# Two-layer transformer trunk with three attention kinds and routed experts

A Trainium2 kernel in raw Bass, and a series of changes to it. Each change is traced through the code, then its result is given.

The kernel keeps the activations of 256 tokens in `xs` and runs `DEPTH` = 2 layers, each engine having its own instruction stream with a `Fori` over layers. In each layer the tensor engine transposes `xs` into PSUM banks `pb`, the copies into `xT` apply the norm columns of `ln_col`, and `xT` is then multiplied with weight units that the sync engine streams through an eight-slot `ring`. Attention steps fill and drain the four `pb` banks in a fixed order; after a second transposition the router assigns tokens, which are sorted through `x_sorted`, passed through 16 experts in windows of 128 slots, and gathered back from `y_sorted`. Order between engines and DMAs comes from explicit semaphores, most of whose targets grow by a fixed amount per layer, with initial credits raised before the loops.

## The inputs

The reference program's inputs, by name, type and shape:

~~~text
x: float32 [1, 256, 2048]
w_in: float32 [2, 2048, 5960]
w_kv_up: float32 [2, 256, 1536]
kv_norm_g: float32 [2, 256]
ret_gn_g: float32 [2, 512]
w_o: float32 [2, 2048, 2048]
ln1_g: float32 [2, 2048]
ln1_b: float32 [2, 2048]
w_router: float32 [2048, 16]
w_gate: float32 [2, 16, 2048, 512]
w_up: float32 [2, 16, 2048, 512]
w_down: float32 [2, 16, 512, 2048]
ln2_g: float32 [2, 2048]
ln2_b: float32 [2, 2048]
~~~

## The kernel

This version passes the check below. Parts that the changes do not touch are left out, as marked.

~~~python
from contextlib import ExitStack
import concourse.bass as bass
from concourse import mybir
F32 = mybir.dt.float32
I32 = mybir.dt.int32
U32 = mybir.dt.uint32
ALU = mybir.AluOpType
ACT = mybir.ActivationFunctionType
AX_X = mybir.AxisListType.X
P = 128
D_MODEL, SEQ, DEPTH = 2048, 256, 2
TILES = SEQ // P
HEAD_DIM = 128
SB_HEADS, RET_HEADS, DSA_HEADS = 6, 4, 6
KV_RANK, IDX_HEADS, IDX_DIM = 256, 8, 64
TOPK = min(256, SEQ // 4)
N_EXPERTS, N_GROUPS, D_FF = 16, 4, 512
PER_GROUP = N_EXPERTS // N_GROUPS
LN_EPS, RMS_EPS, GN_EPS = 1e-5, 1e-6, 1e-6
ALPHA = (2 * DEPTH) ** 0.25
SCALE = HEAD_DIM ** -0.5
IDX_SCALE = IDX_DIM ** -0.5 * IDX_HEADS ** -0.5
NEG = -1.0e30
TAKEN = -3.0e38
C_SBQ = 0
C_SBK = C_SBQ + SB_HEADS * HEAD_DIM
C_SBV = C_SBK + SB_HEADS * HEAD_DIM
C_RQ = C_SBV + SB_HEADS * HEAD_DIM
C_RK = C_RQ + RET_HEADS * HEAD_DIM
C_RV = C_RK + RET_HEADS * HEAD_DIM
C_RG = C_RV + RET_HEADS * HEAD_DIM
C_DQ = C_RG + RET_HEADS * HEAD_DIM
C_CKV = C_DQ + DSA_HEADS * HEAD_DIM
C_QI = C_CKV + KV_RANK
C_KI = C_QI + IDX_HEADS * IDX_DIM
C_W = C_KI + IDX_DIM
D_IN = C_W + IDX_HEADS
KT = D_MODEL // P
NW = 512
KU = 4
CHUNK_UNITS = KT // KU
RING = 8
CHUNKS = [10, 11, 9, 8, 0, 1, 2, 5, 6, 4, 7, 3]
WO_CHUNKS = D_MODEL // NW
IN_UNITS = len(CHUNKS) * CHUNK_UNITS
WO_UNITS = WO_CHUNKS * CHUNK_UNITS
EXPERT_UNITS = 3 * CHUNK_UNITS
MOE = IN_UNITS + WO_UNITS
SLOTS = P
ROWS = 2 * SEQ
COUNTS = 4 * N_EXPERTS + 2
OVER_W, OVER_X, OVER_PE, OVER_ACT, OVER_DVE, OVER_LINK = 16 * EXPERT_UNITS, 32, 10, 6, 5, 3
RT_END = 5 * D_MODEL + 8 * TILES * N_EXPERTS
PAIRS = N_EXPERTS // 2 - 1
PAIR_UNITS = 2 * EXPERT_UNITS
LAYER_UNITS = IN_UNITS + WO_UNITS + N_EXPERTS * EXPERT_UNITS
LAYER_TURNS = LAYER_UNITS // RING
FRONT_0 = MOE
FRONT_ODD = FRONT_0 + 2 * CHUNK_UNITS
BACK_EVEN = FRONT_ODD + 2 * CHUNK_UNITS
FRONT_EVEN = BACK_EVEN + CHUNK_UNITS
BACK_ODD = FRONT_EVEN + 2 * CHUNK_UNITS
LAST = PAIRS * PAIR_UNITS
BACK_LAST = BACK_EVEN + LAST + CHUNK_UNITS
TRI = 3 * P
MOST_OVERS = DEPTH * (ROWS // (SLOTS + 1))
T_ID = 0
T_SUM = T_ID + P
T_NONE = T_SUM + P
T_STRICT = T_NONE + P
T_NSTRICT = T_STRICT + P
T_CAUSAL = T_NSTRICT + P
T_DECAY = T_CAUSAL + P
T_COS = T_DECAY + RET_HEADS * TRI
T_SIN = T_COS + TILES * HEAD_DIM
T_RANK = T_SIN + TILES * HEAD_DIM
T_COLS = T_RANK + N_EXPERTS
T_SLOT = T_COLS
T_ALL = T_SLOT + SLOTS
WO_ORDER = [(n, q) for n in (0, 1) for q in (0, 3)] + [(n, q) for n in (0, 1) for q in (1, 2)]
WO_ORDER += [(n, q) for n in range(2, WO_CHUNKS) for q in (0, 3, 1, 2)]
def width(n):
    return min(NW, D_IN - n * NW)
# ... lines 84 to 134 left out
STEPS = plan()
DRAIN = {"qiT": "act", "ckvT": "dve", "kiT": "act", "idx": "act", "kv": "act", "dqT": "dve", "log": "dve",
         "pT": "act", "out": "dve", "sbT": "act", "z": "dve", "arg": "act", "sbo": "act", "rT": "dve",
         "rs": "dve", "ro": "dve", "ryT": "dve"}
FILLS = [s for s in STEPS if s[0] in DRAIN]
FILL_AT = {s: n for n, s in enumerate(FILLS)}
BANKS = 4
def reads(kind, h):
    return {"idx": [("qiT", h // 4), ("kiT", 0)], "kv": [("ckvT", 0)], "log": [("kv", h), ("dqT", h)],
            "out": [("pT", h)], "z": [("sbT", h)], "arg": [("sbT", h)], "rs": [("rT", h)],
            "sbo": [("arg", h)], "ro": [("rs", h)]}.get(kind, [])
DRAINS = {e: sum(DRAIN[s[0]] == e for s in FILLS) for e in ("act", "dve")}
DRAIN_AT = {s: sum(DRAIN[r[0]] == DRAIN[s[0]] for r in FILLS[:n + 1]) for n, s in enumerate(FILLS)}
ACT_LINKS = 16
DVE_LINKS = 164
POOL_LINKS = 7
XT_FILLS = TILES * KT // 4
NORMS = 4
(N_CKV, N_RET, N_LN1, N_LN2) = range(NORMS)
def trunk(nc, x, w_in, w_kv_up, kv_norm_g, ret_gn_g, w_o, ln1_g, ln1_b, w_router,
          w_gate, w_up, w_down, in_g, in_b, ln_cols, tables, out):
    with ExitStack() as ctx:
        def sb(name, *shape):
            return ctx.enter_context(nc.sbuf_tensor(name, [P, *shape], F32))
        def sem(name):
            return ctx.enter_context(nc.semaphore(name))
# ... lines 161 to 185 left out
        place = ctx.enter_context(nc.sbuf_tensor("place", [P, 2 * TILES], U32))
        overs = sb("overs", 1)
        counts = ctx.enter_context(nc.sbuf_tensor("counts", [P, COUNTS], I32))
# ... lines 189 to 202 left out
        hot = proj[:, RT_END + SLOTS:RT_END + (1 + TILES) * SLOTS].rearrange(
            "p (t s) -> p t s", t=TILES)
        yb = [yT[:, i * KT // 2:(i + 1) * KT // 2, :].rearrange("p k s -> p (k s)") for i in range(2)]
        pp = [ctx.enter_context(nc.psum_tensor(f"pp{i}", [P, NW], F32)) for i in range(4)]
        pb = [ctx.enter_context(nc.psum_tensor(f"pb{i}", [P, NW], F32)) for i in range(BANKS)]
        consts_in = sem("consts_in")
        x_in = [sem(f"x_in{t}") for t in range(TILES)]
        slot_in = sem("slot_in")
        hot_ready = sem("hot_ready")
        layer_in = sem("layer_in")
        lnp_in = sem("lnp_in")
        unit_in = [sem(f"unit_in{i}") for i in range(RING)]
        slots_free = sem("slots_free")
        xt_filled = sem("xt_filled")
        xt_copied = sem("xt_copied")
        chunk_out = sem("chunk_out")
        filled = sem("filled")
        act_drained = sem("act_drained")
        dve_drained = sem("dve_drained")
        ckvn_ready = sem("ckvn_ready")
        rel_ready = sem("rel_ready")
# ... lines 224 to 269 left out
        def freed(l, unit):
            return l * LAYER_UNITS + (RING + unit + 1)
        def wait_drained(eng, l, *steps):
            for which, semaphore in (("act", act_drained), ("dve", dve_drained)):
                at = [DRAIN_AT[s] for s in steps if DRAIN[s[0]] == which]
                if at:
                    eng.wait_ge(semaphore, l * DRAINS[which] + max(at))
        def wait_filled(eng, l, step):
            eng.wait_ge(filled, l * len(FILLS) + FILL_AT[step] + 1)
        def bank(step):
            return pb[FILL_AT[step] % BANKS]
        def wait_apart(eng, semaphore, value):
            eng.wait_ge(semaphore, value)
            eng.sem_inc(waited, 1)
        def col(c, t, n=P):
            return pr[:, t, c:c + n]
        def kvn(r):
            return cols(C_CKV + r * P)
        def cols(c):
            return pr[:, :, c:c + P]
        x_sorted = nc.dram_tensor("x_sorted", (ROWS + SLOTS, D_MODEL), F32, kind="Internal").ap()
        y_sorted = nc.dram_tensor("y_sorted", (ROWS + SLOTS, D_MODEL), F32, kind="Internal").ap()
        def window(eng, e, table):
            return eng.value_load(counts[0:1, bass.ds(e + table * N_EXPERTS, 1)], min_val=0, max_val=ROWS)
        def tokens(eng, e):
            return eng.value_load(counts[0:1, bass.ds(e + N_EXPERTS, 1)], min_val=0, max_val=SEQ)
        def overs_before(eng, e):
            return eng.value_load(counts[0:1, bass.ds(e + 3 * N_EXPERTS, 1)], min_val=0, max_val=MOST_OVERS)
        def most_tokens(eng):
            return eng.value_load(counts[0:1, COUNTS - 2:COUNTS - 1], min_val=0, max_val=SEQ)
        block = ctx.enter_context(nc.Block())
        @block.sync
        def _(sp):
            sp.sem_inc(over_x, 16)
            with sp.Fori(0, DEPTH) as l:
                g = 0
                def unit(src, dst, base, g):
                    if g % RING == 0:
                        wait_apart(sp, slots_free, base + g + 1)
                    else:
                        sp.wait_ge(slots_free, base + g + 1)
                    sp.dma_start(dst, src).then_inc(unit_in[g % RING], 16)
                for n in CHUNKS:
                    for q in range(CHUNK_UNITS):
# ... lines 314 to 317 left out
                for n, q in WO_ORDER:
# ... lines 319 to 321 left out
                    g += 1
                def front(e, u, pair):
                    for i, w in enumerate((w_gate, w_up)):
                        for q in range(CHUNK_UNITS):
                            src = w[bass.ds(l * N_EXPERTS + e, 1), q * KU * P:(q + 1) * KU * P, :]
                            unit(src.rearrange("a (k p) n -> p (a k) n", p=P), ring[:, u % RING, :, :],
                                 l * LAYER_UNITS + pair * PAIR_UNITS, u)
                            u += 1
                def back(e, u, pair):
                    for c in range(WO_CHUNKS):
                        src = w_down[bass.ds(l * N_EXPERTS + e, 1), :, c * NW:(c + 1) * NW]
                        unit(src.rearrange("a (k p) n -> p (a k) n", p=P), ring[:, u % RING, :, :],
                             l * LAYER_UNITS + pair * PAIR_UNITS, u)
                        u += 1
# ... lines 336 to 343 left out
                back(N_EXPERTS - 1, BACK_LAST, 0)
                wait_apart(sp, routed, l + 1)
                most = most_tokens(sp)
                with sp.If(most > SLOTS):
                    wait_apart(sp, slots_free, (l + 1) * LAYER_UNITS + RING)
                    wait_apart(sp, y_out, (l + 1) * (16 * N_EXPERTS) + 32)
                    with sp.Fori(0, N_EXPERTS) as e:
                        n = tokens(sp, e)
                        with sp.If(n > SLOTS):
                            m = overs_before(sp, e)
                            first = window(sp, e, 2)
                            sp.dma_start(xg[0], x_sorted[bass.ds(first, SLOTS), :]).then_inc(over_x, 16)
                            for i, w in enumerate((w_gate, w_up)):
                                for q in range(CHUNK_UNITS):
                                    src = w[bass.ds(l * N_EXPERTS + e, 1), q * KU * P:(q + 1) * KU * P, :]
                                    sp.dma_start(ring[:, i * CHUNK_UNITS + q, :, :],
                                                 src.rearrange("a (k p) n -> p (a k) n", p=P)).then_inc(over_w, 16)
                            wait_apart(sp, over_pe, m * OVER_PE + 5)
                            for q in range(CHUNK_UNITS):
                                src = w_down[bass.ds(l * N_EXPERTS + e, 1), q * P:(q + 1) * P, :]
                                sp.dma_start(ring[:, q, :, :].rearrange("p k n -> p (k n)"),
                                             src.rearrange("a p n -> p (a n)")).then_inc(over_w, 16)
                            wait_apart(sp, over_dve, (m + 1) * OVER_DVE)
                            sp.dma_start(y_sorted[bass.ds(first, SLOTS), :], yb[0]).then_inc(over_x, 16)
                            wait_apart(sp, over_w, (m + 1) * OVER_W)
                            wait_apart(sp, over_x, (m + 1) * OVER_X + 16)
            for t in range(TILES):
                sp.wait_ge(scaled, DEPTH * 2 * TILES + t + 1)
                sp.dma_start(out[0, t * P:(t + 1) * P, :], xs[:, t, :]).then_inc(out_done, 16)
            sp.wait_ge(out_done, 16 * TILES)
            sp.wait_ge(cols_in, 16 * (DEPTH + 1))
        @block.gpsimd
        def _(pool):
            links = [0]
            pool.wait_ge(consts_in, 32)
            for table in (x_sorted, y_sorted):
                pool.dma_start(table[ROWS:ROWS + SLOTS, :], x[0, 0:SLOTS, :]).then_inc(y_out, 16)
            pool.wait_ge(y_out, 32)
            with pool.Fori(0, DEPTH) as l:
                def link(ins):
                    links[0] += 1
                    ins.then_inc(pool_link, 1)
                    pool.wait_ge(pool_link, l * POOL_LINKS + links[0])
# ... lines 387 to 394 left out
                        def table(first, n):
                            return tab[:, first:first + n].unsqueeze(1).broadcast_to([P, RET_HEADS, n])
# ... lines 397 to 407 left out
                for t in range(TILES):
                    for c in range(2):
                        pool.indirect_dma_start(
                            x_sorted, bass.IndirectOffsetOnAxis(ap=place[:, c * TILES + t:c * TILES + t + 1], axis=0),
                            xs[:, t, :], None).then_inc(sorted_out, 16)
                wait_apart(pool, sorted_out, (l + 1) * 64)
                def load(e, par):
                    first = window(pool, e, 0)
                    wait_apart(pool, xw_filled, (l * N_EXPERTS + e) * 4)
                    pool.dma_start(xg[par], x_sorted[bass.ds(first, SLOTS), :]).then_inc(xg_in[par], 16)
                def store(e, par):
                    first = window(pool, e, 0)
                    n = l * N_EXPERTS + e
                    wait_apart(pool, y_copied, n * 4 + 6)
                    wait_apart(pool, y_out, n * 16 + 32)
                    pool.dma_start(y_sorted[bass.ds(first, SLOTS), :], yb[par]).then_inc(y_out, 16)
# ... lines 424 to 436 left out
                for t in range(TILES):
                    for c in range(2):
                        pool.indirect_dma_start(
                            (xg, yb)[t][c], None, y_sorted,
                            bass.IndirectOffsetOnAxis(ap=place[:, c * TILES + t:c * TILES + t + 1], axis=0)).then_inc(
                                back_in[2 * t + c], 16)
            assert links[0] == POOL_LINKS, links
        @block.scalar
        def _(act):
            act.dma_start(ident, tables[:, T_ID:T_ID + P]).then_inc(ident_in, 16)
            for t in range(TILES):
                act.dma_start(xs[:, t, :], x[0, t * P:(t + 1) * P, :]).then_inc(x_in[t], 16)
            act.dma_start(ln_col[:, :, :], ln_cols[0]).then_inc(cols_in, 16)
            act.dma_start(tab[:, P:T_COLS], tables[:, P:T_COLS]).then_inc(consts_in, 16)
            act.dma_start(wr[:, :, :], w_router.rearrange("(k p) e -> p k e", p=P)).then_inc(consts_in, 16)
            act.dma_start(ln_g, in_g[0:1].broadcast_to([P, D_MODEL])).then_inc(lnp_in, 16)
            act.dma_start(ln_b, in_b[0:1].broadcast_to([P, D_MODEL])).then_inc(lnp_in, 16)
            act.sem_inc(hT_ready, 1)
            act.sem_inc(xw_copied, 1)
            links = [0]
            with act.Fori(0, DEPTH) as l:
                def link(ins):
                    links[0] += 1
                    ins.then_inc(act_link, 1)
                    act.wait_ge(act_link, l * ACT_LINKS + links[0])
                def root(which, n):
                    act.wait_ge(var_ready, l * NORMS + which + 1)
                    link(act.activation(rstd[:, 0:n], var[:, 0:n], ACT.Ln))
                    act.activation(rstd[:, 0:n], rstd[:, 0:n], ACT.Exp, scale=-0.5).then_inc(root_ready, 1)
                def copy_xT(i):
                    act.wait_ge(cols_in, l * 16 + 16)
                    for f in range(XT_FILLS):
                        t, k = f // (KT // 4), f % (KT // 4) * 4
                        act.wait_ge(xt_filled, l * (2 * XT_FILLS) + (i * XT_FILLS + f + 1))
                        for j in range(4):
                            last = act.activation(xT[:, k + j, t * P:(t + 1) * P], pb[f % BANKS][:, j * P:(j + 1) * P],
                                                  ACT.Identity, scale=ln_col[:, 2 * i, k + j:k + j + 1],
                                                  bias=ln_col[:, 2 * i + 1, k + j:k + j + 1])
                        last.then_inc(xt_copied, 1)
                act.wait_ge(xt_filled, l * (2 * XT_FILLS) + 1)
                act.dma_start(kvup[:, :, :],
                              w_kv_up[bass.ds(l, 1)].rearrange("a (r p) n -> p (a r) n", p=P)).then_inc(layer_in, 16)
                act.dma_start(kvg_col[:, :],
                              kv_norm_g[bass.ds(l, 1)].rearrange("a p r -> (a p) r")).then_inc(layer_in, 16)
                act.dma_start(gn_col[:, :],
                              ret_gn_g[bass.ds(l, 1)].rearrange("a p h -> (a p) h")).then_inc(layer_in, 16)
                copy_xT(0)
                for kind, h in STEPS:
# ... lines 485 to 526 left out
                    elif kind == "z":
                        wait_filled(act, l, step)
                        link(act.activation(sba[:, h, :], bank(step)[:, 0:TRI], ACT.Abs))
                        link(act.activation(sba[:, h, :], sba[:, h, :], ACT.Exp, scale=-1.0))
                        act.activation(sba[:, h, :], sba[:, h, :], ACT.Ln, bias=1.0).then_inc(ln_ready, 1)
                    elif kind == "arg":
                        wait_filled(act, l, step)
# ... lines 534 to 537 left out
                    elif kind == "gn":
                        act.wait_ge(chunk_out, l * len(CHUNKS) + 11)
                        act.wait_ge(rot_ready, l + 1)
                        act.activation(sig_g, pr[:, :, C_RG:C_RG + RET_HEADS * P], ACT.Exp,
                                       scale=-1.0).then_inc(gexp_ready, 1)
                        root(N_RET, TILES * RET_HEADS)
                act.wait_ge(dve_drained, (l + 1) * DRAINS["dve"])
# ... lines 545 to 547 left out
                act.dma_start(slot, tables[:, T_SLOT:T_SLOT + SLOTS]).then_inc(slot_in, 16)
                root(N_LN1, TILES)
                copy_xT(1)
                act.wait_ge(scaled, l * (2 * TILES) + 2 * TILES)
                act.dma_start(ln_g, in_g[bass.ds(l + 1, 1)].broadcast_to([P, D_MODEL])).then_inc(lnp_in, 16)
                act.dma_start(ln_b, in_b[bass.ds(l + 1, 1)].broadcast_to([P, D_MODEL])).then_inc(lnp_in, 16)
                act.wait_ge(xt_copied, (l + 1) * (2 * XT_FILLS))
                act.dma_start(ln_col[:, :, :], ln_cols[bass.ds(l + 1, 1)].rearrange("a p i k -> p (a i) k")).then_inc(
                    cols_in, 16)
                act.wait_ge(rmax_ready, l + 1)
                act.activation(rt[:, 1], rt[:, 0], ACT.Exp).then_inc(rexp_ready, 1)
                def copy_window(e, par):
                    for f in range(4):
                        act.wait_ge(xw_filled, (l * N_EXPERTS + e) * 4 + (f + 5))
                        act.activation(xT[:, 4 * f:4 * f + 4, par * P:(par + 1) * P],
                                       pb[3][:, :].rearrange("p (k s) -> p k s", k=4), ACT.Copy).then_inc(xw_copied, 1)
                def front(e, par, u, pair, more=True):
                    if more:
                        copy_window(e + 1, 1 - par)
                    n = l * N_EXPERTS + e
                    act.wait_ge(slots_free, l * LAYER_UNITS + pair * PAIR_UNITS + (RING + u + CHUNK_UNITS))
                    act.wait_ge(hT_filled, n + 1)
                    act.activation(sg[par], pp[2 * par][:, :], ACT.Exp, scale=-1.0).then_inc(gate_exp, 1)
                def back(e, par):
                    act.wait_ge(hT_filled, l * N_EXPERTS + e + 3)
                    act.activation(hT[par], pb[0][:, :], ACT.Copy).then_inc(hT_ready, 1)
                copy_window(0, 0)
                front(0, 0, FRONT_0, 0)
                with act.Fori(0, PAIRS) as pair:
                    back(pair * 2, 0)
                    front(pair * 2 + 1, 1, FRONT_ODD, pair)
                    back(pair * 2 + 1, 1)
                    front(pair * 2 + 2, 0, FRONT_EVEN, pair)
                back(N_EXPERTS - 2, 0)
                front(N_EXPERTS - 1, 1, FRONT_ODD + LAST, 0, more=False)
                back(N_EXPERTS - 1, 1)
                wait_apart(act, routed, l + 1)
                most = most_tokens(act)
                with act.If(most > SLOTS):
                    with act.Fori(0, N_EXPERTS) as e:
                        n = tokens(act, e)
                        with act.If(n > SLOTS):
# ... lines 590 to 595 left out
                            act.wait_ge(over_pe, m * OVER_PE + 5)
                            act.activation(sg[0], pp[0][:, :], ACT.Exp, scale=-1.0).then_inc(over_act, 1)
                            act.wait_ge(over_pe, m * OVER_PE + 6)
                            act.activation(hT[0], pb[0][:, :], ACT.Copy).then_inc(over_act, 1)
                root(N_LN2, TILES)
            assert links[0] == ACT_LINKS, links
        @block.tensor
        def _(pe):
# ... lines 604 to 608 left out
            with pe.Fori(0, DEPTH) as l:
                def transpose_x(i):
                    for f in range(XT_FILLS):
                        t, k = f // (KT // 4), f % (KT // 4) * 4
                        if k == 0:
                            pe.wait_ge(normed, l * (2 * TILES) + (i * TILES + t + 1))
                            if i == 0:
                                pe.wait_ge(x_in[t], 16)
                        if f >= BANKS:
                            pe.wait_ge(xt_copied, l * (2 * XT_FILLS) + (i * XT_FILLS + f - BANKS + 1))
                        for j in range(4):
                            last = pe.transpose(pb[f % BANKS][:, j * P:(j + 1) * P],
                                                xs[:, t, (k + j) * P:(k + j + 1) * P], ident)
                        last.then_inc(xt_filled, 1)
                def project_out(u):
                    n, q = WO_ORDER[u]
                    if n >= 2 and q == 0:
                        pe.wait_ge(mix_added, l * WO_CHUNKS + n - 1)
                    i = (IN_UNITS + u) % RING
                    pe.wait_ge(unit_in[i], l * (16 * LAYER_TURNS) + 16 * ((IN_UNITS + u) // RING + 1))
                    for t in range(TILES):
                        for kk in range(KU):
                            last = mm(pp[2 * (n % 2) + t][:, :], yT[:, q * KU + kk, t * P:(t + 1) * P],
                                      ring[:, i, kk, :], start=(q == 0 and kk == 0), stop=(q == 2 and kk == KU - 1))
                    last.then_inc(slots_free, 1)
                transpose_x(0)
                pe.wait_ge(consts_in, 32)
                pe.wait_ge(xt_copied, l * (2 * XT_FILLS) + XT_FILLS)
                for kind, h in STEPS:
                    step = (kind, h)
                    if kind in DRAIN:
                        f = FILL_AT[step]
                        wait_drained(pe, l, *FILLS[max(f - BANKS, 0):max(f - BANKS + 1, 0)], *reads(kind, h))
                        b = bank(step)
                    if kind == "proj":
# ... lines 644 to 676 left out
                    elif kind == "idx":
                        r = slice(IDX_DIM * (h % 2), IDX_DIM * (h % 2) + IDX_DIM)
                        c = C_QI + (h // 2) * P
                        mm(b[:, 0:P], pr[r, 0, c:c + P], dkv[r, 1, 0:P], start=True, stop=True)
                        mm(b[:, P:TRI], pr[r, 1, c:c + P], dkv[r, 1, 0:SEQ], start=True, stop=True).then_inc(filled, 1)
                    elif kind == "kv":
                        pe.wait_ge(layer_in, l * 48 + 48)
# ... lines 684 to 696 left out
                    elif kind == "log":
                        q = cols(C_DQ + h * P)
                        mm(b[:, 0:P], q[:, 0, :], dkv[:, h % 2, 0:P], start=True, stop=True)
                        mm(b[:, P:TRI], q[:, 1, :], dkv[:, h % 2, 0:SEQ], start=True, stop=True).then_inc(filled, 1)
                    elif kind == "pT":
                        pe.wait_ge(p_ready, l * DSA_HEADS + h + 1)
# ... lines 703 to 705 left out
                    elif kind == "out":
                        mm(b[:, 0:P], dkv[:, h % 2, 2 * P:3 * P], dp[:, h % 2, 0:P], start=True, stop=True)
                        mm(b[:, P:SEQ], dkv[:, h % 2, 2 * P:3 * P], dp[:, h % 2, P:SEQ], start=True, stop=False)
                        mm(b[:, P:SEQ], dkv[:, h % 2, 3 * P:4 * P], dp[:, h % 2, SEQ:TRI],
                           start=False, stop=True).then_inc(filled, 1)
                    elif kind in ("sbT", "rT"):
                        if kind == "sbT":
# ... lines 713 to 734 left out
                    elif kind == "sbo":
# ... lines 736 to 738 left out
                        mm(b[:, P:SEQ], col(C_SBV + h * P, 1), sba[:, h, SEQ:TRI], start=False,
                           stop=True).then_inc(filled, 1)
                    elif kind == "ro":
                        pe.wait_ge(chunk_out, l * len(CHUNKS) + 11)
# ... lines 743 to 745 left out
                        mm(b[:, P:SEQ], a[:, SEQ:TRI], col(C_RV + h * P, 1), start=False,
                           stop=True).then_inc(filled, 1)
                    elif kind == "ryT":
                        pe.wait_ge(gn_ready, l + 1)
                        for j in range(4):
                            last = pe.transpose(b[:, j * P:(j + 1) * P],
                                                ro[:, j % 2, (2 * h + j // 2) * P:(2 * h + j // 2 + 1) * P], ident)
                        last.then_inc(filled, 1)
                transpose_x(1)
                pe.wait_ge(xt_copied, (l + 1) * (2 * XT_FILLS))
                for t in range(TILES):
                    for k in range(KT):
                        last = mm(pb[1][:, t * N_EXPERTS:(t + 1) * N_EXPERTS], xT[:, k, t * P:(t + 1) * P], wr[:, k, :],
                                  start=(k == 0), stop=(k == KT - 1))
                last.then_inc(route_filled, 1)
                pe.wait_ge(chosen, l + 1)
                b = pb[2]
                mm(b[:, 0:N_EXPERTS], tab[:, T_STRICT:T_STRICT + P], rt[:, 2, 0, :], start=True, stop=True)
                mm(b[:, N_EXPERTS:2 * N_EXPERTS], tab[:, T_STRICT:T_STRICT + P], rt[:, 2, 1, :], start=True, stop=True)
                mm(b[:, 2 * N_EXPERTS:3 * N_EXPERTS], tab[:, T_NONE:T_NONE + P], rt[:, 2, 0, :], start=True, stop=True)
# ... lines 766 to 769 left out
                def window_part(e, par, f):
                    n = l * N_EXPERTS + e
                    if f == 0:
                        pe.wait_ge(xg_in[par], landed(e, par))
                    pe.wait_ge(xw_copied, n * 4 + (f + 1))
                    for j in range(4):
                        k = 4 * f + j
                        last = pe.transpose(pb[3][:, j * P:(j + 1) * P], xg[par][:, k * P:(k + 1) * P], ident)
                    last.then_inc(xw_filled, 1)
                def landed(e, par):
                    if par:
                        return l * (16 * N_EXPERTS // 2) + (e - 1) * 8 + 16
                    return l * (16 * (N_EXPERTS // 2 - 1)) + e * 8
                def wait_unit(u, pair):
                    pe.wait_ge(unit_in[u % RING], l * (16 * LAYER_TURNS) + pair * (16 * PAIR_UNITS // RING)
                               + 16 * (u // RING + 1))
                def front(e, par, u, pair, more=True):
                    n = l * N_EXPERTS + e
                    pe.wait_ge(xw_copied, n * 4 + 5)
                    pe.wait_ge(h_ready, n + 1)
                    for w in range(2):
                        for q in range(CHUNK_UNITS):
                            wait_unit(u, pair)
                            for kk in range(KU):
                                k = q * KU + kk
                                last = mm(pp[2 * par + w][:, :], xT[:, k, par * P:(par + 1) * P],
                                          ring[:, u % RING, kk, :], start=(k == 0), stop=(k == KT - 1))
                            last.then_inc(slots_free, 1)
                            u += 1
                            if w == 0 and more:
                                window_part(e + 1, 1 - par, q)
                def turn(e, par):
                    n = l * N_EXPERTS + e
                    pe.wait_ge(h_ready, n + 3)
                    pe.wait_ge(hT_ready, n + 1)
                    for k in range(4):
                        last = pe.transpose(pb[0][:, k * P:(k + 1) * P], sg[par][:, k * P:(k + 1) * P], ident)
                    last.then_inc(hT_filled, 1)
                def back(e, par, u, pair):
                    n = l * N_EXPERTS + e
                    pe.wait_ge(hT_ready, n + 2)
                    for c in range(WO_CHUNKS):
                        pe.wait_ge(y_copied, n * 4 + (c + 1))
                        wait_unit(u + c, pair)
                        for k in range(KU):
                            last = mm(pb[1 + c % 2][:, :], hT[par][:, k * P:(k + 1) * P],
                                      ring[:, (u + c) % RING, k, :], start=(k == 0), stop=(k == KU - 1))
                        last.then_inc(slots_free, 1)
# ... lines 818 to 842 left out
                with pe.If(most > SLOTS):
                    with pe.Fori(0, N_EXPERTS) as e:
                        many = tokens(pe, e)
                        with pe.If(many > SLOTS):
# ... lines 847 to 868 left out
                            for c in range(4):
                                if c >= 2:
                                    pe.wait_ge(over_dve, m * OVER_DVE + c)
                                for k in range(4):
                                    wd = ring[:, k, :, :].rearrange("p k n -> p (k n)")
                                    last = mm(pb[1 + c % 2][:, :], hT[0][:, k * P:(k + 1) * P],
                                              wd[:, c * NW:(c + 1) * NW], start=(k == 0), stop=(k == 3))
                                last.then_inc(over_pe, 1)
        @block.vector
        def _(dve):
            links = [0]
            dve.wait_ge(consts_in, 32)
            for t in range(TILES):
                dve.wait_ge(x_in[t], 16)
            dve.sem_inc(h_ready, 2)
            dve.memset(overs[:, :], 0.0)
            dve.sem_inc(y_copied, 2)
            dve.sem_inc(normed, TILES)
            with dve.Fori(0, DEPTH) as l:
                def link(ins, alone=False):
                    links[0] += 1
                    ins.then_inc(dve_link, 1)
                    if alone:
                        wait_apart(dve, dve_link, l * DVE_LINKS + links[0])
                    else:
                        dve.wait_ge(dve_link, l * DVE_LINKS + links[0])
                def ask_root(n, variance, eps):
                    dve.tensor_scalar(var[:, 0:n], variance, eps, None, ALU.add).then_inc(var_ready, 1)
                def take_root(which, n):
                    dve.wait_ge(root_ready, l * NORMS + which + 1)
                    link(dve.tensor_tensor(nt[:, 0:n], rstd[:, 0:n], rstd[:, 0:n], ALU.mult))
                    link(dve.tensor_tensor(nt[:, 0:n], nt[:, 0:n], var[:, 0:n], ALU.mult))
                    link(dve.tensor_scalar(nt[:, 0:n], nt[:, 0:n], -0.5, 1.5, ALU.mult, ALU.add))
                    link(dve.tensor_tensor(rstd[:, 0:n], rstd[:, 0:n], nt[:, 0:n], ALU.mult))
                def layer_norm(which):
                    for t in range(TILES):
                        last = dve.bn_aggr(mv[:, t, :], st[:, t, :, :].rearrange("p a b -> p (a b)"))
                    link(last)
                    ask_root(TILES, mv[:, 0:TILES, 1], LN_EPS)
                    take_root(which, TILES)
                    for t in range(TILES):
                        dve.tensor_scalar(xs[:, t, :], xs[:, t, :], mv[:, t, 0:1], rstd[:, t:t + 1],
                                          ALU.subtract, ALU.mult).then_inc(normed, 1)
                def scale(i):
                    dve.wait_ge(lnp_in, l * 64 + 16 * i + 32)
                    dve.wait_ge(normed, l * (2 * TILES) + (i + TILES))
                    for t in range(TILES):
                        dve.wait_ge(xt_filled, l * (2 * XT_FILLS) + (i // 2 * XT_FILLS + (t + 1) * KT // 4))
                        link(dve.tensor_tensor(xs[:, t, :], xs[:, t, :], ln_g, ALU.mult))
                        last = dve.tensor_tensor(xs[:, t, :], xs[:, t, :], ln_b, ALU.add)
                        last.then_inc(scaled, 1)
                    dve.wait_ge(scaled, l * (2 * TILES) + (i + TILES))
                scale(0)
                for kind, h in STEPS:
                    step = (kind, h)
# ... lines 924 to 976 left out
                    elif kind == "log":
                        wait_filled(dve, l, step)
                        dve.scalar_tensor_tensor(dp[:, h % 2, :], bank(step)[:, 0:TRI], SCALE, sel[:, :],
                                                 ALU.mult, ALU.add).then_inc(dve_drained, 1)
                        wait_drained(dve, l, step)
                        for t, (a, b) in enumerate(((0, P), (P, TRI))):
# ... lines 983 to 994 left out
                    elif kind == "z":
                        dve.wait_ge(ln_ready, l * SB_HEADS + h + 1)
                        dve.scalar_tensor_tensor(sba[:, h, :], bank(step)[:, 0:TRI], 0.0, sba[:, h, :],
                                                 ALU.max, ALU.add).then_inc(dve_drained, 1)
                        wait_drained(dve, l, step)
                        diag = sba[:, h, :].rearrange("p (b j) -> p b j", b=3)[:, 0:3:2, :]
# ... lines 1001 to 1069 left out
                def part(v, i):
                    return v[:, :, i * N_GROUPS:(i + 1) * N_GROUPS]
# ... lines 1072 to 1083 left out
                def best(value, order, mask, n, tmp):
                    def over(v):
                        return v.unsqueeze(2).broadcast_to([P, TILES, n])
                    link(dve.tensor_reduce(nt[:, 0:2], value, AX_X, ALU.max))
                    link(dve.tensor_tensor(mask, value, over(nt[:, 0:2]), ALU.is_equal))
                    link(dve.tensor_tensor(mask, mask, order, ALU.mult))
                    link(dve.tensor_reduce(nt[:, 2:4], mask, AX_X, ALU.max))
                    link(dve.tensor_tensor(mask, mask, over(nt[:, 2:4]), ALU.is_equal))
# ... lines 1092 to 1105 left out
                link(dve.tensor_tensor(wts[:, 1, :], nt[:, 0:2], nt[:, 2:4], ALU.mult))
                dve.tensor_tensor(c1, m1, m2, ALU.add).then_inc(chosen, 1)
                dve.wait_ge(counted, l + 1)
                cn = rt[:, 3:5].rearrange("p i t e -> p (i t e)")
                def part16(i):
                    return cn[:, i * N_EXPERTS:(i + 1) * N_EXPERTS]
# ... lines 1112 to 1142 left out
                dve.tensor_copy(counts[:, COUNTS - 1:COUNTS], overs[:, :]).then_inc(routed, 1)
                def front(e, par, u, pair):
                    n = l * N_EXPERTS + e
                    dve.wait_ge(gate_exp, n + 1)
                    dve.tensor_scalar(sg[par], sg[par], 1.0, None, ALU.add).then_inc(moe_link, 1)
                    dve.wait_ge(moe_link, n * 3 + 1)
                    dve.reciprocal(sg[par], sg[par]).then_inc(moe_link, 1)
                    dve.wait_ge(moe_link, n * 3 + 2)
                    dve.tensor_tensor(sg[par], sg[par], pp[2 * par][:, :], ALU.mult).then_inc(moe_link, 1)
                    dve.wait_ge(moe_link, n * 3 + 3)
                    dve.wait_ge(slots_free, l * LAYER_UNITS + pair * PAIR_UNITS + (RING + u + 2 * CHUNK_UNITS))
                    dve.tensor_tensor(sg[par], sg[par], pp[2 * par + 1][:, :], ALU.mult).then_inc(h_ready, 1)
                def back(e, par, u, pair):
                    n = l * N_EXPERTS + e
                    dve.wait_ge(y_out, n * 16 + 16)
                    for c in range(4):
                        dve.wait_ge(slots_free, l * LAYER_UNITS + pair * PAIR_UNITS + (RING + u + c + 1))
                        dve.tensor_copy(yb[par][:, c * NW:(c + 1) * NW], pb[1 + c % 2][:, :]).then_inc(y_copied, 1)
                front(0, 0, FRONT_0, 0)
                dve.wait_ge(sorted_out, (l + 1) * 64)
                dve.wait_ge(xw_filled, l * (4 * N_EXPERTS) + 8)
                link(dve.tensor_scalar(xs[:, :, :], xs[:, :, :], ALPHA, None, ALU.mult), alone=True)
                with dve.Fori(0, PAIRS) as pair:
                    front(pair * 2 + 1, 1, FRONT_ODD, pair)
                    back(pair * 2, 0, BACK_EVEN, pair)
                    front(pair * 2 + 2, 0, FRONT_EVEN, pair)
                    back(pair * 2 + 1, 1, BACK_ODD, pair)
                front(N_EXPERTS - 1, 1, FRONT_ODD + LAST, 0)
                back(N_EXPERTS - 2, 0, BACK_EVEN + LAST, 0)
                back(N_EXPERTS - 1, 1, BACK_LAST, 0)
                most = most_tokens(dve)
                with dve.If(most > SLOTS):
                    with dve.Fori(0, N_EXPERTS) as e:
                        many = tokens(dve, e)
                        with dve.If(many > SLOTS):
                            m = overs_before(dve, e)
                            dve.wait_ge(over_act, m * OVER_ACT + 5)
                            dve.tensor_scalar(sg[0], sg[0], 1.0, None, ALU.add).then_inc(over_link, 1)
                            dve.wait_ge(over_link, m * OVER_LINK + 1)
                            dve.reciprocal(sg[0], sg[0]).then_inc(over_link, 1)
# ... lines 1183 to 1186 left out
                            for c in range(4):
                                dve.wait_ge(over_pe, m * OVER_PE + (c + 7))
                                dve.tensor_copy(yb[0][:, c * NW:(c + 1) * NW], pb[1 + c % 2][:, :]).then_inc(over_dve, 1)
                for t in range(TILES):
                    for c in range(2):
# ... lines 1192 to 1198 left out
            assert links[0] == DVE_LINKS, links
            dve.wait_ge(lnp_in, DEPTH * 64 + 32)
            dve.wait_ge(normed, DEPTH * 2 * TILES + TILES)
            for t in range(TILES):
                dve.tensor_tensor(xs[:, t, :], xs[:, t, :], ln_g, ALU.mult).then_inc(dve_link, 1)
                dve.wait_ge(dve_link, DEPTH * DVE_LINKS + t + 1)
                dve.tensor_tensor(xs[:, t, :], xs[:, t, :], ln_b, ALU.add).then_inc(scaled, 1)
def constants():
    import numpy as np
# ... lines 1208 to 1231 left out
INPUTS = ["x", "w_in", "w_kv_up", "kv_norm_g", "ret_gn_g", "w_o", "ln1_g", "ln1_b", "w_router",
          "w_gate", "w_up", "w_down"]
def norms(inputs):
    import numpy as np
    n = np.full((1, D_MODEL), 0, inputs["ln2_g"].dtype)
    in_g = np.concatenate([np.ones_like(n), inputs["ln2_g"]])
    in_b = np.concatenate([n, inputs["ln2_b"]])
    first = [np.concatenate([inputs[k], n]) for k in ("ln1_g", "ln1_b")]
    cols = np.stack([a.reshape(DEPTH + 1, KT, P).transpose(0, 2, 1) for a in (in_g, in_b, *first)], 2)
    return {"in_g": in_g, "in_b": in_b, "ln_cols": np.ascontiguousarray(cols)}
def kernel(**inputs):
# ... lines 1243 to 1248 left out
    for name in INPUTS + list(laid):
# ... lines 1250 to 1255 left out
        args[name] = nc.dram_tensor(f"in_{name}", a.shape, F32, kind="ExternalInput").ap()
    args["out"] = nc.dram_tensor("result", (1, SEQ, D_MODEL), F32, kind="ExternalOutput").ap()
# ... lines 1258 to 1261 left out
~~~

## The check

Each version is built for the chip and then run in the instruction-level simulator with its race detector on. The run must end, and the outputs must be finite and agree with the reference within bounds. A version can fail by a data race (a PSUM bank conflict among them), a semaphore race, a deadlock, NaN or inf, wrong values, a read of memory that it has not written, or a refusal by the build. The simulator fills memory that was never written with NaN and refuses most reads of bytes that still belong to an earlier tile.

## Change 1, to the kernel above

~~~diff
--- before.py
+++ after.py
@@ -206,7 +206,7 @@
         pp = [ctx.enter_context(nc.psum_tensor(f"pp{i}", [P, NW], F32)) for i in range(4)]
         pb = [ctx.enter_context(nc.psum_tensor(f"pb{i}", [P, NW], F32)) for i in range(BANKS)]
         consts_in = sem("consts_in")
-        x_in = [sem(f"x_in{t}") for t in range(TILES)]
+        x_in = sem("x_in")
         slot_in = sem("slot_in")
         hot_ready = sem("hot_ready")
         layer_in = sem("layer_in")
@@ -445,7 +445,7 @@
         def _(act):
             act.dma_start(ident, tables[:, T_ID:T_ID + P]).then_inc(ident_in, 16)
             for t in range(TILES):
-                act.dma_start(xs[:, t, :], x[0, t * P:(t + 1) * P, :]).then_inc(x_in[t], 16)
+                act.dma_start(xs[:, t, :], x[0, t * P:(t + 1) * P, :]).then_inc(x_in, 16)
             act.dma_start(ln_col[:, :, :], ln_cols[0]).then_inc(cols_in, 16)
             act.dma_start(tab[:, P:T_COLS], tables[:, P:T_COLS]).then_inc(consts_in, 16)
             act.dma_start(wr[:, :, :], w_router.rearrange("(k p) e -> p k e", p=P)).then_inc(consts_in, 16)
@@ -613,7 +613,7 @@
                         if k == 0:
                             pe.wait_ge(normed, l * (2 * TILES) + (i * TILES + t + 1))
                             if i == 0:
-                                pe.wait_ge(x_in[t], 16)
+                                pe.wait_ge(x_in, 16 * (t + 1))
                         if f >= BANKS:
                             pe.wait_ge(xt_copied, l * (2 * XT_FILLS) + (i * XT_FILLS + f - BANKS + 1))
                         for j in range(4):
@@ -878,8 +878,7 @@
         def _(dve):
             links = [0]
             dve.wait_ge(consts_in, 32)
-            for t in range(TILES):
-                dve.wait_ge(x_in[t], 16)
+            dve.wait_ge(x_in, 16 * TILES)
             dve.sem_inc(h_ready, 2)
             dve.memset(overs[:, :], 0.0)
             dve.sem_inc(y_copied, 2)
~~~

The two per-tile semaphores `x_in[t]` become one `x_in` that both loads of `xs` raise, with the tensor engine waiting for `16 * (t + 1)` and the vector engine for `16 * TILES`. Two things are to be checked: whether each transpose in `transpose_x(0)` starts only after its own tile of `xs` has landed, and whether the vector engine raises `normed` only after both loads are complete.

`act` issues the two loads of `xs[:, t, :]` one after the other, and each adds 16 to `x_in`. For tile 0 the tensor engine's `pe.wait_ge(x_in, 16 * (t + 1))` asks for 16. The Trainium skill, page "DMA: Bandwidth & Descriptors", says that the 16 comes from engines that finish independently and that two DMAs in flight can fill one count together, so 16 alone does not prove that tile 0 has landed. The wait on `normed` just before it asks for `t + 1` in layer 0, and the transposes stand behind both waits. The order therefore rests on what raises `normed`.

The vector engine raises it from 0 to 2 with `dve.sem_inc(normed, TILES)`. Ahead of that line stands `dve.wait_ge(x_in, 16 * TILES)`, which asks for 32. Each load gives 16 and no more, so 32 is reached only when both loads are whole. The later increments of `normed` come from `layer_norm`, further on in the same program. Both tiles have landed before the first transpose starts, and in layer 1 `x_in` simply stays at 32.

Verdict: it passes the check.

Result: the version passed the check.

## Change 2, on top of change 1

~~~diff
--- before.py
+++ after.py
@@ -371,7 +371,6 @@
                 sp.wait_ge(scaled, DEPTH * 2 * TILES + t + 1)
                 sp.dma_start(out[0, t * P:(t + 1) * P, :], xs[:, t, :]).then_inc(out_done, 16)
             sp.wait_ge(out_done, 16 * TILES)
-            sp.wait_ge(cols_in, 16 * (DEPTH + 1))
         @block.gpsimd
         def _(pool):
             links = [0]
~~~

The sync engine's closing wait for `cols_in` at `16 * (DEPTH + 1)` is removed, so its program ends with the wait for `out_done`. Two things are to be checked: whether every load that raises `cols_in` is still in the copies in `copy_xT` preceded by its own wait, and whether the `ln_col` load issued in the last layer is known to be complete before the kernel ends.

`act` adds 16 to `cols_in` for `ln_cols[0]` before its loop, and 16 in each layer for `ln_cols[bass.ds(l + 1, 1)]`. With `DEPTH` = 2 that makes three loads, with totals 16, 32 and 48. `copy_xT` opens with `act.wait_ge(cols_in, l * 16 + 16)`, which is 16 in layer 0 and 32 in layer 1. Each next load is issued after `copy_xT(1)` of the current layer, so the counts do not mix. Rows 0 and 1 are awaited before they are read.

The pass with `l` = 1 issues the load of row 2, which takes `cols_in` from 32 to 48. The loop then ends, so `copy_xT` never runs with a target of 48. `sp` now finishes on `sp.wait_ge(out_done, 16 * TILES)`, which counts the two stores of `out` and not this load.

The program ends with the increment to 48 awaited by no engine, a semaphore race on `cols_in`. Row 2 feeds no copy, so the values in `out` would be unharmed on a chip; what is broken is the check's rule.

Verdict: it fails with a semaphore race.

Result: the version failed with a semaphore race.

~~~text
SemaphoreRace: The program ends on core 0 but no engine of the core is ordered after these semaphore increments. Wait for each on core 0 before the program ends (a plain Pool drain also waits for Pool's own DMAs):
  semaphore $138 cols_in: Activation (I-2027) (incremented it to 48)
~~~

## Change 3, to the kernel above

This one passes the check and is taken as given; a later change starts from it.

~~~diff
--- before.py
+++ after.py
@@ -572,7 +572,8 @@
                     act.wait_ge(hT_filled, l * N_EXPERTS + e + 3)
                     act.activation(hT[par], pb[0][:, :], ACT.Copy).then_inc(hT_ready, 1)
                 copy_window(0, 0)
-                front(0, 0, FRONT_0, 0)
+                front(0, 0, FRONT_0, 0, more=False)
+                copy_window(1, 1)
                 with act.Fori(0, PAIRS) as pair:
                     back(pair * 2, 0)
                     front(pair * 2 + 1, 1, FRONT_ODD, pair)
~~~

## Change 4, on top of change 3

~~~diff
--- before.py
+++ after.py
@@ -214,7 +214,8 @@
         unit_in = [sem(f"unit_in{i}") for i in range(RING)]
         slots_free = sem("slots_free")
         xt_filled = sem("xt_filled")
-        xt_copied = sem("xt_copied")
+        xt_act = sem("xt_act")
+        xt_dve = sem("xt_dve")
         chunk_out = sem("chunk_out")
         filled = sem("filled")
         act_drained = sem("act_drained")
@@ -287,6 +288,10 @@
             return cols(C_CKV + r * P)
         def cols(c):
             return pr[:, :, c:c + P]
+        def xT_parts(i, f):
+            t, k = f // (KT // 4), f % (KT // 4) * 4
+            return [(xT[:, k + j, t * P:(t + 1) * P], pb[f % BANKS][:, j * P:(j + 1) * P],
+                     ln_col[:, 2 * i, k + j:k + j + 1], ln_col[:, 2 * i + 1, k + j:k + j + 1]) for j in range(4)]
         x_sorted = nc.dram_tensor("x_sorted", (ROWS + SLOTS, D_MODEL), F32, kind="Internal").ap()
         y_sorted = nc.dram_tensor("y_sorted", (ROWS + SLOTS, D_MODEL), F32, kind="Internal").ap()
         def window(eng, e, table):
@@ -443,10 +448,10 @@
             assert links[0] == POOL_LINKS, links
         @block.scalar
         def _(act):
+            act.dma_start(ln_col[:, :, :], ln_cols[0]).then_inc(cols_in, 16)
             act.dma_start(ident, tables[:, T_ID:T_ID + P]).then_inc(ident_in, 16)
             for t in range(TILES):
                 act.dma_start(xs[:, t, :], x[0, t * P:(t + 1) * P, :]).then_inc(x_in[t], 16)
-            act.dma_start(ln_col[:, :, :], ln_cols[0]).then_inc(cols_in, 16)
             act.dma_start(tab[:, P:T_COLS], tables[:, P:T_COLS]).then_inc(consts_in, 16)
             act.dma_start(wr[:, :, :], w_router.rearrange("(k p) e -> p k e", p=P)).then_inc(consts_in, 16)
             act.dma_start(ln_g, in_g[0:1].broadcast_to([P, D_MODEL])).then_inc(lnp_in, 16)
@@ -465,14 +470,11 @@
                     act.activation(rstd[:, 0:n], rstd[:, 0:n], ACT.Exp, scale=-0.5).then_inc(root_ready, 1)
                 def copy_xT(i):
                     act.wait_ge(cols_in, l * 16 + 16)
-                    for f in range(XT_FILLS):
-                        t, k = f // (KT // 4), f % (KT // 4) * 4
+                    for f in range(0, XT_FILLS, 2):
                         act.wait_ge(xt_filled, l * (2 * XT_FILLS) + (i * XT_FILLS + f + 1))
-                        for j in range(4):
-                            last = act.activation(xT[:, k + j, t * P:(t + 1) * P], pb[f % BANKS][:, j * P:(j + 1) * P],
-                                                  ACT.Identity, scale=ln_col[:, 2 * i, k + j:k + j + 1],
-                                                  bias=ln_col[:, 2 * i + 1, k + j:k + j + 1])
-                        last.then_inc(xt_copied, 1)
+                        for to, out_of, gain, bias in xT_parts(i, f):
+                            last = act.activation(to, out_of, ACT.Identity, scale=gain, bias=bias)
+                        last.then_inc(xt_act, 1)
                 act.wait_ge(xt_filled, l * (2 * XT_FILLS) + 1)
                 act.dma_start(kvup[:, :, :],
                               w_kv_up[bass.ds(l, 1)].rearrange("a (r p) n -> p (a r) n", p=P)).then_inc(layer_in, 16)
@@ -551,7 +553,8 @@
                 act.wait_ge(scaled, l * (2 * TILES) + 2 * TILES)
                 act.dma_start(ln_g, in_g[bass.ds(l + 1, 1)].broadcast_to([P, D_MODEL])).then_inc(lnp_in, 16)
                 act.dma_start(ln_b, in_b[bass.ds(l + 1, 1)].broadcast_to([P, D_MODEL])).then_inc(lnp_in, 16)
-                act.wait_ge(xt_copied, (l + 1) * (2 * XT_FILLS))
+                act.wait_ge(xt_act, (l + 1) * XT_FILLS)
+                act.wait_ge(xt_dve, (l + 1) * XT_FILLS)
                 act.dma_start(ln_col[:, :, :], ln_cols[bass.ds(l + 1, 1)].rearrange("a p i k -> p (a i) k")).then_inc(
                     cols_in, 16)
                 act.wait_ge(rmax_ready, l + 1)
@@ -616,7 +619,7 @@
                             if i == 0:
                                 pe.wait_ge(x_in[t], 16)
                         if f >= BANKS:
-                            pe.wait_ge(xt_copied, l * (2 * XT_FILLS) + (i * XT_FILLS + f - BANKS + 1))
+                            pe.wait_ge((xt_act, xt_dve)[f % 2], l * XT_FILLS + ((i * XT_FILLS + f - BANKS) // 2 + 1))
                         for j in range(4):
                             last = pe.transpose(pb[f % BANKS][:, j * P:(j + 1) * P],
                                                 xs[:, t, (k + j) * P:(k + j + 1) * P], ident)
@@ -634,7 +637,8 @@
                     last.then_inc(slots_free, 1)
                 transpose_x(0)
                 pe.wait_ge(consts_in, 32)
-                pe.wait_ge(xt_copied, l * (2 * XT_FILLS) + XT_FILLS)
+                pe.wait_ge(xt_act, l * XT_FILLS + XT_FILLS // 2)
+                pe.wait_ge(xt_dve, l * XT_FILLS + XT_FILLS // 2)
                 for kind, h in STEPS:
                     step = (kind, h)
                     if kind in DRAIN:
@@ -753,7 +757,8 @@
                                                 ro[:, j % 2, (2 * h + j // 2) * P:(2 * h + j // 2 + 1) * P], ident)
                         last.then_inc(filled, 1)
                 transpose_x(1)
-                pe.wait_ge(xt_copied, (l + 1) * (2 * XT_FILLS))
+                pe.wait_ge(xt_act, (l + 1) * XT_FILLS)
+                pe.wait_ge(xt_dve, (l + 1) * XT_FILLS)
                 for t in range(TILES):
                     for k in range(KT):
                         last = mm(pb[1][:, t * N_EXPERTS:(t + 1) * N_EXPERTS], xT[:, k, t * P:(t + 1) * P], wr[:, k, :],
@@ -911,10 +916,15 @@
                         dve.tensor_scalar(xs[:, t, :], xs[:, t, :], mv[:, t, 0:1], rstd[:, t:t + 1],
                                           ALU.subtract, ALU.mult).then_inc(normed, 1)
                 def scale(i):
+                    dve.wait_ge(cols_in, l * 16 + 16)
+                    for f in range(1, XT_FILLS, 2):
+                        dve.wait_ge(xt_filled, l * (2 * XT_FILLS) + (i // TILES * XT_FILLS + f + 1))
+                        for to, out_of, gain, bias in xT_parts(i // TILES, f):
+                            last = dve.tensor_scalar(to, out_of, gain, bias, ALU.mult, ALU.add)
+                        last.then_inc(xt_dve, 1)
                     dve.wait_ge(lnp_in, l * 64 + 16 * i + 32)
                     dve.wait_ge(normed, l * (2 * TILES) + (i + TILES))
                     for t in range(TILES):
-                        dve.wait_ge(xt_filled, l * (2 * XT_FILLS) + (i // 2 * XT_FILLS + (t + 1) * KT // 4))
                         link(dve.tensor_tensor(xs[:, t, :], xs[:, t, :], ln_g, ALU.mult))
                         last = dve.tensor_tensor(xs[:, t, :], xs[:, t, :], ln_b, ALU.add)
                         last.then_inc(scaled, 1)
~~~

The copies from `pb` into `xT` are split between the scalar engine (even fills) and the vector engine (odd fills, in `scale`), with `xt_copied` becoming `xt_act` and `xt_dve`. Two things are to be checked: whether every reuse of a bank and read of `xT` waits for the right engine's count, and whether `scale` overwrites `xs` only after all transposes of it.

`XT_FILLS` is 8 and `BANKS` is 4, so fills `f` and `f - 4` share a bank and a parity: the scalar engine reads banks 0 and 2, the vector engine 1 and 3. Each engine raises its count by 4 per pass, 8 per layer. For `f` = 4 to 7 the wait on `(xt_act, xt_dve)[f % 2]` asks, in layer 0, for 1, 1, 2, 2 in pass 0 and 5, 5, 6, 6 in pass 1, which are the copies of fills `f - 4`. Before `pe` reads `xT` it waits for both counts, at 4 and then 8 in layer 0. The reload of `ln_col` also waits for both, and the vector engine reads `ln_col` behind `cols_in` at `l * 16 + 16`.

In `scale` the last odd fill is 7, so its final `xt_filled` target is the pass's base plus 8, meaning all transposes of both tiles. The multiplies by `ln_g` come after that loop, which covers the removed per-tile targets of 4 and 8. Fills 0 to 3 need no copy, and fill `f` needs only that of `f - 4`, so the copies and fills close no circle.

Verdict: it passes the check.

Result: the version passed the check.

## Change 5, on top of change 4

~~~diff
--- before.py
+++ after.py
@@ -575,8 +575,7 @@
                     act.wait_ge(hT_filled, l * N_EXPERTS + e + 3)
                     act.activation(hT[par], pb[0][:, :], ACT.Copy).then_inc(hT_ready, 1)
                 copy_window(0, 0)
-                front(0, 0, FRONT_0, 0, more=False)
-                copy_window(1, 1)
+                front(0, 0, FRONT_0, 0)
                 with act.Fori(0, PAIRS) as pair:
                     back(pair * 2, 0)
                     front(pair * 2 + 1, 1, FRONT_ODD, pair)
@@ -883,13 +882,13 @@
         @block.vector
         def _(dve):
             links = [0]
+            dve.sem_inc(normed, TILES)
             dve.wait_ge(consts_in, 32)
             for t in range(TILES):
                 dve.wait_ge(x_in[t], 16)
             dve.sem_inc(h_ready, 2)
             dve.memset(overs[:, :], 0.0)
             dve.sem_inc(y_copied, 2)
-            dve.sem_inc(normed, TILES)
             with dve.Fori(0, DEPTH) as l:
                 def link(ins, alone=False):
                     links[0] += 1
~~~

The scalar engine's `copy_window(1, 1)` returns inside its first `front`, and the vector engine's initial increment of `normed` moves ahead of its waits on `consts_in` and `x_in`. Two things are to be checked: whether `transpose_x(0)` has its own waits for everything it reads once `normed` is raised early, and whether window 1's copies and the gate `Exp` can proceed in that order without a deadlock.

`transpose_x(0)` reads `xs[:, t, :]` and `ident`. With `normed` at 2 from the start, its first wait passes at once in layer 0, and `pe.wait_ge(x_in[t], 16)` holds each tile; every `x_in[t]` counts one load only. `ident` is issued ahead of those loads on the same queue, and all three span 128 partitions, hence 16 engines. The Trainium skill, page "DMA: Bandwidth & Descriptors", states that an engine's semaphore write lands after every earlier write of that engine, so `x_in[0]` at 16 covers `ident` too. `pe.wait_ge(consts_in, 32)` still follows before `STEPS`, and the vector engine keeps its waits ahead of `scale(0)`.

In layer 0 `window_part(1, 1, f)` waits for `xg_in[1]` at 16 and `xw_copied` at `5 + f`. One initial credit and window 0's four copies give 5, and each copy gives the next. `copy_window(1, 1)` waits for `xw_filled` alone, so the `Exp` may follow it. These `act` lines equal those of the printed passing kernel, and the version it starts from altered in `pe` only the `xt_copied` waits, so the window waits form the same chain.

Verdict: it passes the check.

Result: the version passed the check.
